# A change to a kernel

A Trainium2 kernel in Tile. Each change is traced through the code before it is run; then its result is given, and at the end why.

## The inputs

From the reference program:

~~~python
D_MODEL = 2048
BATCH = 1
SEQ = 256
DEPTH = 1
DEC_BATCH = 8
DEC_SEQ = 1
PAST_LEN = 2048
PAGE_SIZE = 128
N_META = 16
H_RET = 8
DK_RET = D_MODEL // H_RET
DV_RET = D_MODEL // H_RET
DK_HG = 128
H_HG = D_MODEL // DK_HG
DV_HG = D_MODEL // H_HG
D_FF = ((8 * D_MODEL // 3 + 127) // 128) * 128
CHUNK_RET = 128
CHUNK_HG = 64
N_PROJ = 10
ALPHA = (2 * DEPTH) ** 0.25
BETA = (8 * DEPTH) ** -0.25
LN_EPS = 1e-5
ROPE_BASE = 10000.0
kernel_name = "hybrid_retention_hgrn2_macaron_step"
_drawn_inputs = setup_inputs
def setup_inputs(seed: int = 0) -> dict:
    key = jax.random.key(seed)
    ks = jax.random.split(key, 21)
    f32 = jnp.float32
    sD = D_MODEL ** -0.5
    sF = D_FF ** -0.5
    def nrm(k, shape, scale):
        return jax.random.normal(k, shape, f32) * scale
    return {
        "x_prompt": nrm(ks[0], (BATCH, SEQ, D_MODEL), 1.0),
        "x_sample": nrm(ks[1], (DEC_BATCH, DEC_SEQ, D_MODEL), 1.0),
        "state_ret": nrm(ks[2], (DEPTH, DEC_BATCH, H_RET, DK_RET, DV_RET), 0.5),
        "state_hgrn": nrm(ks[3], (DEPTH, DEC_BATCH, H_HG, DK_HG, DV_HG), 0.5),
        "meta_tokens": nrm(ks[4], (N_META, D_MODEL), 1.0),
        "ln1_g": 1.0 + nrm(ks[5], (DEPTH, D_MODEL), 0.02),
        "ln1_b": nrm(ks[6], (DEPTH, D_MODEL), 0.02),
        "ffn1_w_gate": nrm(ks[7], (DEPTH, D_MODEL, D_FF), sD),
        "ffn1_w_up": nrm(ks[8], (DEPTH, D_MODEL, D_FF), sD),
        "ffn1_w_down": nrm(ks[9], (DEPTH, D_FF, D_MODEL), sF * BETA),
        "w_in": nrm(ks[10], (DEPTH, D_MODEL, N_PROJ * D_MODEL), sD),
        "hgrn_lb_logits": nrm(ks[11], (DEPTH + 1, D_MODEL), 0.1),
        "hgrn_norm_g": 1.0 + nrm(ks[12], (DEPTH, D_MODEL), 0.02),
        "w_out": nrm(ks[13], (DEPTH, D_MODEL, D_MODEL), sD * BETA),
        "ln2_g": 1.0 + nrm(ks[14], (DEPTH, D_MODEL), 0.02),
        "ln2_b": nrm(ks[15], (DEPTH, D_MODEL), 0.02),
        "ffn2_w_gate": nrm(ks[16], (DEPTH, D_MODEL, D_FF), sD),
        "ffn2_w_up": nrm(ks[17], (DEPTH, D_MODEL, D_FF), sD),
        "ffn2_w_down": nrm(ks[18], (DEPTH, D_FF, D_MODEL), sF * BETA),
        "ln3_g": 1.0 + nrm(ks[19], (DEPTH, D_MODEL), 0.02),
        "ln3_b": nrm(ks[20], (DEPTH, D_MODEL), 0.02),
    }
def setup_inputs(seed=0):
    import zlib
    import numpy as np
    out = dict(_drawn_inputs(seed))
    spreads = {}
    factors = {'hgrn_norm_g': 8.0, 'ln2_g': 2.744, 'ln2_b': 2.709, 'ln3_g': 2.912, 'ln3_b': 2.871}
    for name, (base, spread) in spreads.items():
        noise = np.random.default_rng([zlib.crc32(name.encode()), seed]).standard_normal(out[name].shape)
        drawn = base * np.exp(spread * noise) if base else spread * noise
        out[name] = __import__('jax').numpy.asarray(drawn.astype(out[name].dtype))
    for name, factor in factors.items():
        out[name] = (out[name] * factor).astype(out[name].dtype)
    return out
~~~

## The kernel

This version passes the check below. Parts that the changes do not touch are left out, as marked.

~~~python
import math
from contextlib import ExitStack
import numpy as np
import concourse.bass as bass
import concourse.tile as tile
from concourse import mybir
from concourse._compat import with_exitstack
F32 = mybir.dt.float32
F32R = mybir.dt.float32r
U8 = mybir.dt.uint8
AF = mybir.ActivationFunctionType
ALU = mybir.AluOpType
PSUM = bass.MemoryType.PSUM
DRAM = bass.MemoryType.DRAM
P = 128
D = 2048
KC = D // P
DFF = 5504
FC = DFF // P
NMETA, SEQ, NS = 16, 256, 8
LP = NMETA + SEQ
T = LP + NS
TL = T - NMETA
PAST = 2048
HR, HG = 8, 16
ALPHA = 2.0 ** 0.25
EPS = 1e-5
U = 8
WP = P + 4
XP = 296
XH = XP // 2
WARM = 11
PE_CENTRED = 9
EARLY = 3
KSC = 1.0 / 16.0
LEVELS = (1, 2, 4, 8, 16, 32, 64)
MASKED = 4
MASKS = {1: [0], 2: [1, MASKED], 4: [2], 8: [3, MASKED + 1]}
W_LEVEL = 6
SCORES = ((0, 0, SEQ, P), (SEQ, P - NMETA, 2 * P - P + NMETA, P), (2 * SEQ - P + NMETA, SEQ - NMETA, NMETA, LP - 2 * P))
NSC = SCORES[2][0] + SCORES[2][2]
GAMMA = [1.0 - 2.0 ** (-5.0 - h) for h in range(HR)]
def pairs(x):
    return x.rearrange("p (b a) -> p b a", a=2)
def apart(x):
    return x.rearrange("p (b a) -> p a b", a=2)
class Halves:
    def __init__(self, tile, half, n):
        self.parts = tile.rearrange("p (a b) -> p a b", b=half)[:, :, : n // 2]
        self.all = tile.rearrange("p (a b) -> p b a", b=half)
        self.n = n
    def __getitem__(self, cols):
        c0, c1, _ = cols.indices(self.n)
        return self.all[:, c0 // 2 : c1 // 2, :]
def ffn_up_groups():
    g = []
    for m in range(0, FC, 2):
        ms = list(range(m, min(m + 2, FC)))
        g.append([("g", x) for x in ms] + [("u", x) for x in ms])
    return g
def down_groups():
    return [[m] for m in range(KC)]
def out_groups():
    return [[0, 1, 2, 3]] + [[m] for m in range(4, KC)]
QKV_ORDER = ["f", "q_h", "i_h", "q_r", "k_r", "v_r"]
LIVE = {"q_r", "q_h", "g_r", "g_h", "a_r", "a_h"}
PART = {"q_r": 0, "k_r": 1, "v_r": 2, "g_r": 3, "q_h": 4, "f": 5, "i_h": 6, "g_h": 7, "a_r": 8, "a_h": 9}
def qkv_groups(u):
    gs = [[(n, 2 * u), (n, 2 * u + 1)] for n in QKV_ORDER]
    if u == 0:
        gs = [gs[0] + gs[1], gs[2] + gs[3]] + gs[4:]
    return gs
def gate_groups(u):
    gs = []
    for c in (2 * u, 2 * u + 1):
        gs.append([("g_r", c), ("a_r", c)])
        gs.append([("g_h", c), ("a_h", c)])
    return gs
def in_groups():
    gs = qkv_groups(0)
    for u in range(1, HR):
        gs = gs + qkv_groups(u) + gate_groups(u - 1)
    return gs + gate_groups(HR - 1)
def block_order(groups, nk):
    return [(k, m) for g in groups for k in range(nk) for m in g]
@with_exitstack
def trunk(ctx: ExitStack, tc: tile.TileContext, A, O):
    nc = tc.nc
    cst = ctx.enter_context(tc.tile_pool(name="cst", bufs=1))
    xp = ctx.enter_context(tc.tile_pool(name="xp", bufs=1))
    rp = ctx.enter_context(tc.tile_pool(name="rp", bufs=1))
    wp = ctx.enter_context(tc.tile_pool(name="wp", bufs=3))
    ps_a = ctx.enter_context(tc.tile_pool(name="ps_a", bufs=4, space=PSUM))
    ps_m = ctx.enter_context(tc.tile_pool(name="ps_m", bufs=4, space=PSUM))
    drp = ctx.enter_context(tc.tile_pool(name="drp", bufs=2, space=DRAM))
    ctx.enter_context(tc.manual_schedule(engines={mybir.EngineType.PE}))
    def acc_bank(name):
        return ps_a.tile([P, 512], F32, tag="acc", name=name)
    def mx_bank(name):
        return ps_m.tile([P, 512], F32, tag="mx", name=name)
    ident = cst.tile([P, P], F32, tag="ident", name="ident")
    ones = cst.tile([P, P], F32, tag="ones", name="ones")
    ones_r = cst.tile([P, P], F32R, tag="ones_r", name="ones_r")
    eps_l = cst.tile([P, 1], F32, tag="eps_l", name="eps_l")
    eps_h = cst.tile([P, 1], F32, tag="eps_h", name="eps_h")
    lnp = cst.tile([P, 6, KC], F32, tag="lnp", name="lnp")
    lbt = cst.tile([P, 2, KC], F32, tag="lbt", name="lbt")
    ngt = cst.tile([P, KC], F32, tag="ngt", name="ngt")
    lb = cst.tile([P, KC], F32, tag="lb", name="lb")
    olb = cst.tile([P, KC], F32, tag="olb", name="olb")
    dec = cst.tile([P, 3, HR], F32, tag="dec", name="dec")
    msk = cst.tile([P, MASKED + 2, 2 * P], U8, tag="msk", name="msk")
    lnb = cst.tile([P, 2, 2, KC], F32R, tag="lnb", name="lnb")
# ... lines 114 to 117 left out
    def turn(n):
        return tc.high_priority(offset=tc.tile_snap_priority() + 100 * (40 - n))
    def stream(w_dram, turns=False):
        n_units = w_dram.shape[0]
        state = {"u": -1, "j": U, "hi": None, "lo": None}
        def load(u):
            parts = [(0, U, None)]
            if turns and u < KC // 2:
                parts = [(0, U // 2, 1), (U // 2, U, 2)] if u == 0 else [(0, U, 2 * u + 2)]
            raw = wp.tile([P, U, P], F32, tag="raw", name=f"raw{u}", bufs=3)
            hi = wp.tile([P, U, WP], F32R, tag="whi", name=f"whi{u}")[:, :, :P]
            lo = wp.tile([P, U, WP], F32R, tag="wlo", name=f"wlo{u}")[:, :, :P]
            src = w_dram[u].rearrange("p (b c) -> p b c", b=U)
            for j0, j1, n in parts:
                with tc.high_priority() if n is None else turn(n):
                    nc.sync.dma_start(raw[:, j0:j1, :], src[:, j0:j1, :])
                    for j in range(j0, j1, 2 if n == 1 else j1 - j0):
                        jn = j + 2 if n == 1 else j1
                        nc.scalar.copy(hi[:, j:jn, :], raw[:, j:jn, :])
                    nc.vector.tensor_tensor(out=lo[:, j0:j1, :], in0=raw[:, j0:j1, :], in1=hi[:, j0:j1, :].bitcast(F32), op=ALU.subtract)
            return hi, lo
        def block():
            if state["j"] == U:
                state["u"] += 1
                assert state["u"] < n_units
                state["hi"], state["lo"] = load(state["u"])
                state["j"] = 0
            j = state["j"]
            state["j"] += 1
            return state["hi"][:, j, :], state["lo"][:, j, :]
        return block
    def dense(block, nk, outs, xhi, xlo, cols=slice(0, T), hook=None, parts_in_turn=False):
        n = len(outs)
        if isinstance(cols, slice):
            cols = [cols] * n
        for k in range(nk):
# ... lines 154 to 162 left out
            if hook is not None:
                hook(k)
    def split(hi, lo, x):
        if isinstance(hi, Halves):
            hi, lo, x = hi.parts, lo.parts, apart(x)
        nc.scalar.copy(hi, x)
        nc.vector.tensor_tensor(out=lo, in0=x, in1=hi.bitcast(F32), op=ALU.subtract)
    def sums(out, hilo, part=slice(None)):
        for i, x in enumerate(hilo):
            if isinstance(x, Halves):
                o, x = pairs(out), x[:]
            elif len(x.shape) == 3 and x[:, part].shape[1] == 2:
                o, x = pairs(out), x[:, part].rearrange("p a b -> p b a")
            else:
                o, x = out, x[:, part]
            nc.tensor.matmul(o, ones_r, x, start=i == 0, stop=i == 1)
    def mul(out, a, b):
        nc.vector.tensor_tensor(out=out, in0=a, in1=b, op=ALU.mult)
    def bias(b):
        return {} if b is None else {"bias": b}
    def mul_biased(out, o, b, x):
        if b is None:
            mul(out, x, o)
        else:
            nc.vector.scalar_tensor_tensor(out=out, in0=o, scalar=b, in1=x, op0=ALU.add, op1=ALU.mult)
    def add(out, a, b):
        nc.vector.tensor_tensor(out=out, in0=a, in1=b, op=ALU.add)
    def sub(out, a, b):
        nc.vector.tensor_tensor(out=out, in0=a, in1=b, op=ALU.subtract)
    def rsqrt(tile_of, sums, scale, eps):
        v = tile_of("rv")
        r = tile_of("rr")
        t = tile_of("rt")
        nc.scalar.activation(v, sums, AF.Identity, bias=eps, scale=scale)
        nc.scalar.activation(r, v, AF.Abs_reciprocal_sqrt)
        mul(t, r, r)
        nc.vector.scalar_tensor_tensor(out=t, in0=t, scalar=-0.5, in1=v, op0=ALU.mult, op1=ALU.mult)
        nc.vector.scalar_tensor_tensor(out=r, in0=t, scalar=1.5, in1=r, op0=ALU.add, op1=ALU.mult)
        return r
    xh = [None] * KC
    xl = [None] * KC
    def x_tiles(c, which, n=T):
        for x, nm in ((xh, "xh"), (xl, "xl")):
            x[c] = Halves(xp.tile([P, XP], F32R, tag=f"{nm}{c}", name=f"{nm}{which}_{c}"), XH, n)
    def row_tile(name, n=T):
        return rp.tile([P, n], F32, tag=name, name=name)
    class Norm:
        def __init__(self, which, n, whole, lead):
            self.which, self.n, self.whole, self.lead = which, n, whole, lead
            self.g, self.b = lnp[:, 2 * which - 2, :], lnp[:, 2 * which - 1, :]
            self.d, self.dx = [None] * KC, [None] * KC
            self.c, self.waiting = None, []
            if lead:
                self.bs = lnb[:, which - 1]
                split(self.bs[:, 0, :], self.bs[:, 1, :], self.b)
        def parts(self, x, *names):
            hilo = [Halves(rp.tile([P, T], F32R, tag=name, name=name), T // 2, self.n) for name in names]
            split(*hilo, x)
            return hilo
        def row(self, name):
            return row_tile(name)[:, : self.n]
        def residual(self, m, other, op):
            n = self.n
            a = ALPHA if self.whole else 2.0 * ALPHA
            self.dx[m] = dx = row_tile(f"d{m}", T + 2)
            self.d[m] = d = dx[:, :n]
            x0, o = xh[m].n - n, pairs(d)
            nc.vector.scalar_tensor_tensor(out=o, in0=xl[m][x0:].bitcast(F32), scalar=a, in1=pairs(other), op0=ALU.mult, op1=op)
            nc.vector.scalar_tensor_tensor(out=o, in0=xh[m][x0:].bitcast(F32), scalar=a, in1=o, op0=ALU.mult, op1=ALU.add)
            if self.lead:
                nc.gpsimd.memset(dx[:, n : n + 2], 1.0)
        def chunk(self, m, f):
            if self.d[m] is not None:
                add(self.d[m], self.d[m], f)
                self.shifted(m)
                return
            self.residual(m, f, ALU.add)
            if self.c is None:
                self.waiting.append(m)
            else:
                sub(self.d[m], self.d[m], self.c)
                self.shifted(m)
        def ahead(self, m):
            if self.c is not None:
                self.residual(m, self.c, ALU.subtract)
        def shift(self):
            n = self.n
            pc = mx_bank("pc")
            nc.tensor.matmul(pc[:, :n], ones, self.d[0], start=True, stop=True)
            self.c = self.row("lnc")
            nc.scalar.mul(self.c, pc[:, :n], 1.0 / P)
            self.s1, self.s2 = self.row("ls1"), self.row("ls2")
            for m in self.waiting:
                sub(self.d[m], self.d[m], self.c)
                self.shifted(m)
# ... lines 258 to 278 left out
        def stats(self):
            n = self.n
            p1, p2 = mx_bank("p1"), mx_bank("p2")
            sums(p1[:, :n], self.parts(self.s1, "rv", "rr"))
            sums(p2[:, :n], self.parts(self.s2, "rt", "lnq"))
            self.mean = self.row("lnc")
            nc.scalar.mul(self.mean, p1[:, :n], 1.0 / D)
            var = self.row("lnq")
            mul(var, self.mean, self.mean)
            nc.vector.scalar_tensor_tensor(out=var, in0=p2[:, :n], scalar=1.0 / D, in1=var, op0=ALU.mult, op1=ALU.subtract)
            self.r = rsqrt(self.row, var, 1.0, (eps_h if self.whole else eps_l))
        def first(self, block, outs, x0s):
            n = self.n
            def hook(k):
                if k == 5:
                    self.stats()
# ... lines 295 to 302 left out
        def second(self, block, outs, x0s, into=()):
            dense(block, KC, outs, xh, xl, [slice(x0, self.n + 2) for x0 in x0s])
            self.normalise()
            return self.corrected(outs, x0s, into)
        def corrected(self, outs, x0s, into=()):
            ys = []
            for i, (o, x0) in enumerate(zip(outs, x0s)):
                w = self.n - x0
                wgb = rp.tile([P, 2], F32, tag=f"wgb{i}", name="wgb")
# ... lines 312 to 320 left out
        def normalise(self):
            for c in range(KC):
                d, b = self.d[c], self.b[:, c : c + 1]
                x_tiles(c, self.which, self.n)
                nc.scalar.activation(xh[c].parts, apart(d), AF.Identity, bias=b)
                nc.vector.scalar_tensor_tensor(
                    out=xl[c].parts, in0=apart(d), scalar=b, in1=xh[c].parts.bitcast(F32), op0=ALU.add, op1=ALU.subtract)
        def finish(self, out):
# ... lines 329 to 351 left out
            yo = ctx.enter_context(tc.tile_pool(name="yo", bufs=1))
            for c0 in range(0, KC, 2):
                y = yo.tile([P, 2, n], F32, tag=f"y{c0}", name=f"y{c0}")
# ... lines 355 to 365 left out
    def ffn(i, block, w_dn, which, before=None):
        n = T if before is None else TL
        cols = slice(0, n)
        with tc.tile_pool(name=f"h{i}", bufs=1) as hp:
            hh, hl = [None] * FC, [None] * FC
            for gn, grp in enumerate(ffn_up_groups()):
# ... lines 372 to 379 left out
                for j in range(ng):
                    m = grp[j][1]
                    sg = hp.tile([P, n], F32, tag="sg", name=f"sg{m}", bufs=2)
# ... lines 383 to 385 left out
                    hh[m] = Halves(hp.tile([P, n], F32R, tag=f"hh{m}", name=f"hh{m}"), n // 2, n)
                    hl[m] = Halves(hp.tile([P, n], F32R, tag=f"hl{m}", name=f"hl{m}"), n // 2, n)
                    split(hh[m], hl[m], sg)
            if before is not None:
                warm = hp.tile([P, 1], F32, tag="warm", name="warm")
# ... lines 391 to 399 left out
    with tc.tile_pool(name="inp", bufs=2) as ip:
        def tokens(queue, c0, c1):
            x0 = ip.tile([P, c1 - c0, T], F32, tag=f"x0{c0}", name=f"x0{c0}", bufs=1)
            queue.dma_start(x0, A["x"][:, c0:c1, :])
            for c in range(c0, c1):
                x_tiles(c, 0)
                split(xh[c], xl[c], x0[:, c - c0, :])
        pw = mx_bank("pw")
        for _ in range(WARM):
# ... lines 409 to 415 left out
        mf = ip.tile([P, MASKED + 2, 2 * P], F32, tag="mf", name="mf", bufs=1)
        nc.sync.dma_start(mf[:, :MASKED, :], A["msk"])
        for i, mi in enumerate((1, 3)):
            part = ip.tile([P, 1], F32, tag=f"part{i}", name="part", bufs=1)
# ... lines 420 to 435 left out
    with tc.tile_pool(name="yp", bufs=1) as yp:
        def parts(pool, cs):
            for n, x in (("yh", yh), ("yl", yl)):
                for c in cs:
                    x[c] = Halves(pool.tile([P, TL], F32R, tag=f"{n}{c}", name=f"{n}{c}"), TL // 2, TL)
        yh, yl, ys = [None] * KC, [None] * KC, [None] * KC
        parts(yp, range(EARLY))
        with tc.tile_pool(name="mp", bufs=1) as mp:
            rows = {n: (r if isinstance(r, list) else [r]) for n, r in {
                "cos": "d0", "sin": "d1", "gs": ["d2", "d3"], "gt": ["d4", "d5"], "y": "d6", "rot": ["d7", "d8"],
                "sro": "d9", "osh": "d10", "osr": "d11", "T2": "d12", "T4": "d13", "sqh": "ls1", "sq2": "ls2", "kth": ["d14", "d15"], "hhi": "d14", "hlo": "d15", "pr0": "d14", "pr1": "d15", "pr2": "d10", "rhi": "ls2", "rlo": "lnc",
                "sqr": "lnq", "cen": "lnc", "rv": "rv", "rr": "rr", "rt": "rt",
            }.items()}
            def tmp(name, shape=(P, T), bufs=1, dt=F32, tag=None):
                if name in rows:
                    rows[name] = rows[name][1:] + rows[name][:1]
                    return rp.tile(list(shape), dt, tag=rows[name][-1], name=name)
                return mp.tile(list(shape), dt, tag=tag or name, name=name, bufs=bufs)
            mxl = mp.tile([P, KC], F32, tag="mxl", name="mxl")
# ... lines 455 to 485 left out
            def pump(_=None):
                for th in list(threads):
                    th[1] -= 1
                    if th[1] <= 0:
                        th[1] = next(th[0], None)
                        if th[1] is None:
                            threads.remove(th)
            def start(gen, wait):
                threads.append([gen, wait])
            def project(groups):
                for grp in groups:
# ... lines 497 to 511 left out
            def evacuate(n, c0, c1, o0, o1, b0, b1):
# ... lines 513 to 549 left out
                elif n in ("g_r", "g_h"):
# ... lines 551 to 564 left out
                    else:
# ... lines 566 to 568 left out
                        ys[c0] = y if c0 < EARLY else yp.tile([P, TL], F32, tag=f"y{c0}", name=f"y{c0}")
# ... lines 570 to 573 left out
            BLOCKS = ((0, P), (P, P), (2 * P, T - 2 * P))
            def upper_lower_upper(out, x):
                n = x.shape[0]
                nc.scalar.copy(out[:n], x)
                nc.scalar.copy(out[64 : 64 + n], x)
                sub(out[32 : 32 + n], x, out[:n].bitcast(F32))
            def upper_upper_lower(out, x):
                n = x.shape[0]
                nc.scalar.copy(out[:n], x)
                nc.scalar.copy(out[32 : 32 + n], x)
                sub(out[64 : 64 + n], x, out[:n].bitcast(F32))
            def rows_out(src, width, tag):
                scr = drp.tile([NS, width], F32, tag=tag + "d", name=tag + "d")
                nc.sync.dma_start(scr, src)
                return scr
            def alone(qd, q):
                for e in range(2):
                    nc.vector.tensor_copy(qd[:, :, 128 * e + e : 128 * e + 128 : 32], q[:, :, SEQ + 4 * e : SEQ + 4 * e + 4])
            def sample_columns(on, po, os):
                nc.tensor.transpose(po[:, 3 * P :], os, ident)
                nc.vector.tensor_copy(
                    on[:, SEQ:].rearrange("p (e j) -> p e j", e=2), po[:, 3 * P :].rearrange("p (j c) -> p c j", c=32)[:, 0:2, :])
            def mix_hg(u, f, k, q, v):
# ... lines 597 to 600 left out
                Q = tmp("Q", (P, 2, SEQ))
                K = tmp("K", (P, 2, LP))
# ... lines 603 to 610 left out
                def load(h):
                    sms.append(tmp("smh", (P, NS, P), bufs=2))
                    vbs.append(tmp("vbh", (P, NS, P), bufs=2))
                    nc.sync.dma_start(vbs[h], vrow[h].partition_broadcast(P))
                    nc.sync.dma_start(sms[h], A["sg"][2 * u + h])
                hilo = [tmp("prod" + t, (P, 3, SEQ), dt=F32R, tag=t, bufs=2) for t in ("smh", "vbh")]
                for i in range(3):
                    pr = tmp(f"pr{i}", (P, SEQ))
                    if i < 2:
                        mul(pr, q[:, i, :SEQ], k[:, i, NMETA:LP])
                    else:
                        mul(pr.rearrange("p (h c) -> p h c", h=2), Q[:, :, 1::2], K[:, :, NMETA::2])
                    split(hilo[0][:, i], hilo[1][:, i], pr)
                vt = tmp("vth", (P, 2, 2, P))
                vrow = []
                for h in range(2):
                    pt = mx_bank("pt")
                    for b in range(2):
                        nc.tensor.transpose(pt[:, b * P : (b + 1) * P], v[:, h, NMETA + b * P : NMETA + (b + 1) * P], ident)
# ... lines 630 to 633 left out
                    if h:
                        nc.scalar.copy(vsm[:64], x)
                        for c in range(2):
                            vrow.append(rows_out(vsm[32 * c + 24 : 32 * c + 32, :], P, f"vh{c}"))
                            upper_lower_upper(vm[:, c, :], x[32 * c : 32 * c + NMETA])
                    yield 1
                yield 9
                pd = mx_bank("pd")
                sums(pd, hilo, slice(0, 2))
                for h in range(2):
                    nc.vector.tensor_tensor(
                        out=acc[:, 2 * P * h : 2 * P * (h + 1)].rearrange("p (b c) -> p b c", b=2),
                        in0=pd.rearrange("p (b c h) -> p h b c", b=2, h=2)[:, h],
                        in1=ident.unsqueeze(1).to_broadcast([P, 2, P]), op=ALU.mult)
                Tt = f
                for s in LEVELS:
                    if s == 4:
                        for h in range(2):
                            pl = mx_bank("pl")
                            for b in range(2):
                                nc.tensor.matmul(
                                    pl[:, 192 * b : 192 * b + 192], K[:, h, NMETA + b * P : NMETA + b * P + P],
                                    Qm.rearrange("p i (x c) -> p i x c", x=4)[:, :, 2 * h + b, :], start=True, stop=True)
                            for i, (sl, mi) in enumerate(((4, MASKS[4][0]), (8, MASKS[8][0]), (8, MASKS[8][1]))):
                                nc.vector.copy_predicated(
                                    acc[:, 2 * P * h : 2 * P * (h + 1)].rearrange("p (b n t s) -> p b n t s", b=2, t=2, s=sl)[:, :, :, 1, :],
                                    msk[:, mi, :P].rearrange("p (b n s) -> p b n s", b=2, s=sl),
                                    pl[:, :384].rearrange("p (b i n s) -> p b i n s", b=2, i=3, s=sl)[:, :, i])
                    elif s != 8:
                        pl = mx_bank("pl")
                    if s == 1:
                        sums(pl[:, :SEQ], hilo, 2)
                    elif s == 2:
                        sums(pl, hilo)
                    for h in range(2 if s > 8 else 0):
                        for b in range(2):
                            k0, q0, o = NMETA + b * P, b * P, (2 * h + b) * s
                            if s == 64:
                                j = 64 * b
                                nc.tensor.matmul(
                                    pl[j : j + s, h * s : (h + 1) * s], K[:, h, k0 : k0 + s], Q[:, h, q0 + s : q0 + 2 * s],
                                    start=True, stop=True, tile_position=(0, j))
                            else:
                                for j in range(0, P, 2 * s):
                                    nc.tensor.matmul(
                                        pl[j : j + s, o : o + s], K[:, h, k0 + j : k0 + j + s],
                                        Q[:, h, q0 + j + s : q0 + j + 2 * s], start=True, stop=True, tile_position=(0, j))
                    if s == NMETA:
                        Tt = Tt[:, :, 1:]
                    k0 = 0 if s < NMETA else NMETA
                    n = LP - k0
                    nb = n // s
                    m = nb // 2
                    t2 = Tt[:, :, :nb].rearrange("p h (n t) -> p h n t", t=2)
                    kv = K[:, :, k0:].rearrange("p h (n t s) -> p h n t s", t=2, s=s)
                    qv = Q.rearrange("p h (n t s) -> p h n t s", t=2, s=s)
                    mq = SEQ // (2 * s)
                    mul(kv[:, :, :, 0, :], kv[:, :, :, 0, :], t2[:, :, :, 1].unsqueeze(3).to_broadcast([P, 2, m, s]))
                    if s != 4:
                        mul(qv[:, :, :, 1, :], qv[:, :, :, 1, :], t2[:, :, m - mq :, 0].unsqueeze(3).to_broadcast([P, 2, mq, s]))
                    Tn = tmp(f"T{2 * s}", (P, 2, m))
                    mul(Tn, t2[:, :, :, 0], t2[:, :, :, 1])
                    Tt = Tn
                    if s == 1:
                        q4 = Q.rearrange("p h (n t i) -> p h n t i", t=2, i=2)[:, :, :, 1, :]
                        hilo = [tmp("prod" + t, (P, 2, SEQ), dt=F32R, tag=t, bufs=2) for t in ("smh", "vbh")]
                        for j in range(2):
                            pr = tmp(f"pr{j}", (P, SEQ))
                            mul(pr.rearrange("p (h n i) -> p h n i", h=2, i=2), q4,
                                K[:, :, NMETA + j :: 4].unsqueeze(3).to_broadcast([P, 2, SEQ // 4, 2]))
                            split(hilo[0][:, j], hilo[1][:, j], pr)
                    if s == 2:
                        Qm = tmp("Qm", (P, 3, 2 * P), tag="smh", bufs=2)
                        qf = Q.rearrange("p h c -> p (h c)")
                        odd = [qf.rearrange("p (n t s) -> p n t s", t=2, s=sl)[:, :, 1, :] for sl in (4, 8)]
                        nc.scalar.copy(Qm[:, 0, :].rearrange("p (n s) -> p n s", s=4), odd[0])
                        t4 = Tt[:, :, NMETA // 4 :].rearrange("p h (n t) -> p h n t", t=2)[:, :, :, 0]
                        q4 = Q.rearrange("p h (n t s) -> p h n t s", t=2, s=4)[:, :, :, 1, :]
                        mul(q4, q4, t4.unsqueeze(3).to_broadcast([P, 2, 32, 4]))
                        nc.scalar.copy(Qm[:, 1, :].rearrange("p (n s) -> p n s", s=8), odd[1])
                        t4 = Tt[:, :, NMETA // 4 :].rearrange("p h (n t) -> p h n t", t=4)[:, :, :, 1]
                        mul(Qm[:, 2, :].rearrange("p (h n s) -> p h n s", h=2, s=8),
                            Q.rearrange("p h (n t s) -> p h n t s", t=2, s=8)[:, :, :, 1, :],
                            t4.unsqueeze(3).to_broadcast([P, 2, 16, 8]))
                    if s in (4, 8):
                        pass
                    elif s == 64:
                        for b in range(2):
                            nc.scalar.copy(
                                acc[:s, :].rearrange("p (h b n s) -> p h b n s", h=2, b=2, s=s)[:, :, b, 1, :],
                                pl[b * s : (b + 1) * s, : 2 * s].rearrange("p (h s) -> p h s", h=2))
                    elif s >= 16:
                        for j in range(0, 128 // s, 2):
                            nc.scalar.copy(
                                acc[j * s : (j + 1) * s, :].rearrange("p (x n s) -> p x n s", x=4, s=s)[:, :, j + 1, :],
                                pl[j * s : (j + 1) * s, : 4 * s].rearrange("p (x s) -> p x s", x=4))
                    else:
                        x = pl.rearrange("p (c j) -> p j c", j=2) if s == 2 else pl.rearrange("p (j c) -> p j c", j=2)
                        for j, mi in enumerate(MASKS[s]):
                            nc.vector.copy_predicated(
                                acc.rearrange("p (n t s) -> p n t s", t=2, s=s)[:, :, 1, :],
                                msk[:, mi, :].rearrange("p (n s) -> p n s", s=s),
                                x[:, j].rearrange("p (n s) -> p n s", s=s))
                    if s in (16, 32):
                        load(s // 32)
                    if s != 4:
                        yield W_LEVEL + 2 * (s <= 2 or u == 1) + calm
# ... lines 741 to 761 left out
                for h in range(2):
                    S = tmp("Sh", (P, 3, P), bufs=2)
# ... lines 764 to 785 left out
                def outputs(h):
# ... lines 787 to 798 left out
                    return hilo
                def norm(h, hilo):
                    pv = mx_bank("pv")
                    sums(pv[:, :TL], hilo)
                    r = rsqrt(lambda name: tmp(name, (P, TL)), pv[:, :TL], 1.0 / P, eps_h)
                    mul(on[:, h, :], on[:, h, :], r)
# ... lines 805 to 812 left out
            def centre(x):
                np_, n = x.shape[0], x.shape[1]
                m = tmp("cen", (P, n))[:np_]
                nc.vector.tensor_reduce(out=m, in_=x, op=ALU.add, axis=mybir.AxisListType.X)
                nc.vector.tensor_scalar(out=m, in0=m, scalar1=1.0 / 256, scalar2=None, op0=ALU.mult)
                nc.vector.tensor_tensor(out=x, in0=x, in1=m.unsqueeze(2).to_broadcast([np_, n, 256]), op=ALU.subtract)
            def mix_ret(u, q, k, v):
# ... lines 820 to 823 left out
                def load(e):
                    for c in range(2):
                        sms.append(tmp("smr", (P, 4, 256), bufs=4))
                        nc.sync.dma_start(sms[2 * e + c], A["sr"][u, c, :, 4 * e : 4 * e + 4, :])
                load(0)
                NB = BLOCKS[2][1]
# ... lines 830 to 858 left out
                def scores(out, b):
                    _, l0, n, nk = SCORES[b]
                    for c in range(2):
                        nc.tensor.matmul(
                            out[:nk, :n], k[:, c, b * P : b * P + nk], q[:, c, l0 : l0 + n], start=c == 0, stop=c == 1)
                for b in range(2):
                    scores(psc[:, SCORES[b][0] :], b)
                scr = dt
                c2 = SCORES[2][0]
                mul(scr[:, :c2], psc[:, :c2], dt[:, :c2])
                scrs = [scr[:, SCORES[0][0] : SCORES[1][0]], scr[:, SCORES[1][0] : c2], sc2]
                yield 2
                for c in range(2):
                    pst = mx_bank("psr")
                    f = slice(c * P, (c + 1) * P)
                    todo = [(ks[:, i, b, f], vs[:, j, b, :].rearrange("p (c f) -> p c f", c=2)) for b in range(2) for i, j in ((0, 0), (0, 1), (1, 0))]
                    todo.append((ks2[:, c, :], vs2))
# ... lines 876 to 883 left out
                vlast = vt2.rearrange("p c f -> p (c f)")[:NB]
                centre(vlast.unsqueeze(1))
                upper_lower_upper(vs2.rearrange("p c f -> p (c f)"), vlast)
                for e in range(2):
                    vb = tmp("vbr", (P, 4, 256))
                    nc.sync.dma_start(vb, vrow[4 * e : 4 * e + 4, :].partition_broadcast(P))
                    for c in range(2):
                        sm = sms[2 * e + c]
                        nc.scalar.mul(sm, sm, GAMMA[u])
                        for j in range(4):
                            t = LP + 4 * e + j
                            nc.vector.scalar_tensor_tensor(
                                out=sm[:, j, :], in0=vb[:, j, :], scalar=k[:, c, t : t + 1], in1=sm[:, j, :],
                                op0=ALU.mult, op1=ALU.add)
                        nc.sync.dma_start(O["srs"][u, c, :, 4 * e : 4 * e + 4, :], sm)
                    yield 1 + 4 * (1 - e)
                yield 18 + 2 * calm
                pq = mx_bank("pqr")
                scores(pq[:, 256:], 2)
                for e in range(2):
# ... lines 904 to 942 left out
        with tc.tile_pool(name="yq", bufs=1) as yq:
# ... lines 944 to 956 left out
def _pack(order, block):
    n = len(order)
    assert n % U == 0
    out = np.empty((n // U, P, U, P), np.float32)
    for i, (k, m) in enumerate(order):
        out[i // U, :, i % U, :] = block(k, m)
    return out.reshape(n // U, P, U * P)
# ... lines 964 to 982 left out
    msk = np.zeros((P, MASKED, 4, 64), np.float32)
    for li, s in enumerate(LEVELS[:MASKED]):
        nb = np.arange(64) // s
# ... lines 986 to 990 left out
def _features(a):
    a = np.asarray(a)
    return np.ascontiguousarray(np.moveaxis(a.reshape(a.shape[:-1] + (KC, P)), -1, 0))
def _layout(inp):
    I = {k: np.asarray(v) for k, v in inp.items()}
    A = _tables()
# ... lines 997 to 1004 left out
    def blk(w):
        return lambda k, m: w[k * P : (k + 1) * P, m * P : (m + 1) * P]
# ... lines 1007 to 1012 left out
    def in_block(k, m):
        n, c = m
        base = PART[n] * D
        rows = wi[k * P : (k + 1) * P]
        if n in ("q_r", "k_r"):
            h, e = divmod(c, 2)
            return rows[:, base + h * 256 + e : base + (h + 1) * 256 : 2]
        return rows[:, base + c * P : base + (c + 1) * P]
    A["w_in"] = _pack(block_order(in_groups(), KC), in_block)
    return A
_OUTS = {
# ... lines 1024 to 1029 left out
def kernel(**inputs):
# ... lines 1031 to 1034 left out
    A = {
        n: nc.dram_tensor(f"in_{n}", a.shape, mybir.dt.from_np(a.dtype), kind="ExternalInput").ap()
        for n, a in arrays.items()
    }
    O = {n: nc.dram_tensor(f"out_{n}", s, F32, kind="ExternalOutput").ap() for n, s in _OUTS.items()}
# ... lines 1040 to 1050 left out
~~~

## The check

Each version is built for the chip and then run in the instruction-level simulator with its race detector on. The run must end, and the outputs must be finite and agree with the reference within bounds. A version can fail by a data race, a semaphore race, a deadlock, NaN or inf, wrong values, a read of memory that it has not written, or a refusal by the build. The simulator fills memory that was never written with NaN and refuses most reads of bytes that still belong to an earlier tile. Tile gives a tile its slot at its first write; tiles of one tag take their slots in the order in which the code first writes them, while other ready work may be reordered; a deadlock over slots is found when the kernel is built. The race detector takes semaphore waits and drains, with what follows from them, as order. Queue order serves between TensorE's matmuls and transposes, except in the row-tile case below; on another engine it does not order a compute instruction's write after an earlier compute instruction's read, whatever the distance. It also counts as data races, when nothing orders them, two engines on one PSUM bank and 32-partition quadrant, reads included; two matmuls from different row tiles of one tiling mode into one bank and quadrant; and two Pool instructions in which different Q7 cores both read or both write the same 16 partitions, the cores being counted from each operand's start partition. A wait on an engine's compute instruction covers its earlier compute instructions. Most reads of SBUF or PSUM bytes last written under another tensor's name are refused, padding included.

## Change 1, to the kernel above

~~~diff
--- before.py
+++ after.py
@@ -443,7 +443,7 @@
         with tc.tile_pool(name="mp", bufs=1) as mp:
             rows = {n: (r if isinstance(r, list) else [r]) for n, r in {
                 "cos": "d0", "sin": "d1", "gs": ["d2", "d3"], "gt": ["d4", "d5"], "y": "d6", "rot": ["d7", "d8"],
-                "sro": "d9", "osh": "d10", "osr": "d11", "T2": "d12", "T4": "d13", "sqh": "ls1", "sq2": "ls2", "kth": ["d14", "d15"], "hhi": "d14", "hlo": "d15", "pr0": "d14", "pr1": "d15", "pr2": "d10", "rhi": "ls2", "rlo": "lnc",
+                "sro": "d9", "osh": "d10", "osr": "d11", "T2": "d12", "T4": "d13", "sqh": "ls1", "sq2": "ls2", "kth": ["d14", "d15"], "hhi": "d14", "hlo": "d15", "rhi": "ls2", "rlo": "lnc",
                 "sqr": "lnq", "cen": "lnc", "rv": "rv", "rr": "rr", "rt": "rt",
             }.items()}
             def tmp(name, shape=(P, T), bufs=1, dt=F32, tag=None):
@@ -613,14 +613,63 @@
                     vbs.append(tmp("vbh", (P, NS, P), bufs=2))
                     nc.sync.dma_start(vbs[h], vrow[h].partition_broadcast(P))
                     nc.sync.dma_start(sms[h], A["sg"][2 * u + h])
-                hilo = [tmp("prod" + t, (P, 3, SEQ), dt=F32R, tag=t, bufs=2) for t in ("smh", "vbh")]
-                for i in range(3):
-                    pr = tmp(f"pr{i}", (P, SEQ))
-                    if i < 2:
-                        mul(pr, q[:, i, :SEQ], k[:, i, NMETA:LP])
-                    else:
-                        mul(pr.rearrange("p (h c) -> p h c", h=2), Q[:, :, 1::2], K[:, :, NMETA::2])
-                    split(hilo[0][:, i], hilo[1][:, i], pr)
+                Ts = {1: f}
+                def sides(s):
+                    k0 = 0 if s < NMETA else NMETA
+                    m = (LP - k0) // (2 * s)
+                    Tt = Ts[s] if k0 == 0 or s > NMETA else Ts[s][:, :, 1:]
+                    return k0, m, Tt[:, :, : 2 * m].rearrange("p h (n t) -> p h n t", t=2)
+                def scale_k(s):
+                    k0, m, t2 = sides(s)
+                    x = K[:, :, k0:].rearrange("p h (n t s) -> p h n t s", t=2, s=s)[:, :, :, 0, :]
+                    mul(x, x, t2[:, :, :, 1].unsqueeze(3).to_broadcast([P, 2, m, s]))
+                def odd(s):
+                    return Q.rearrange("p h (n t s) -> p h n t s", t=2, s=s)[:, :, :, 1, :]
+                def scale_q(s):
+                    _, m, t2 = sides(s)
+                    n = SEQ // (2 * s)
+                    mul(odd(s), odd(s), t2[:, :, m - n :, 0].unsqueeze(3).to_broadcast([P, 2, n, s]))
+                def join(s):
+                    _, m, t2 = sides(s)
+                    Ts[2 * s] = tmp(f"T{2 * s}", (P, 2, m))
+                    mul(Ts[2 * s], t2[:, :, :, 0], t2[:, :, :, 1])
+                def side_by_side(s):
+                    x = tmp("Qm", (P, 3, 2 * P), tag="smh", bufs=2)
+                    part = lambda i, s: x[:, i, :].rearrange("p (h n s) -> p h n s", h=2, s=s)
+                    nc.scalar.copy(part(0, s), odd(s))
+                    scale_q(s)
+                    nc.scalar.copy(part(1, 2 * s), odd(2 * s))
+                    k0 = NMETA // s
+                    t4 = Ts[s][:, :, k0 : k0 + SEQ // s].rearrange("p h (n t) -> p h n t", t=4)[:, :, :, 1]
+                    mul(part(2, 2 * s), odd(2 * s), t4.unsqueeze(3).to_broadcast([P, 2, SEQ // (4 * s), 2 * s]))
+                    return x
+                def blocks(x, s, own=None):
+                    x = x.rearrange("p i (x j c) -> p i x j c", x=4, j=4)
+                    for h in range(2):
+                        pl = mx_bank("pl")
+                        half = pl.rearrange("p (b c) -> p b c", b=2)
+                        for b in range(2):
+                            for j in range(0, P, 32):
+                                kk = K[:, h, NMETA + b * P + j : NMETA + b * P + j + 32]
+                                o = half[j : j + 32, b, :192].rearrange("p (i c) -> p i c", i=3)[:, :, j // 2 : j // 2 + 16]
+                                nc.tensor.matmul(o, kk, x[:, :, 2 * h + b, j // 32, :], start=True, stop=True, tile_position=(0, j))
+                                if own is not None:
+                                    nc.tensor.matmul(
+                                        half[j : j + 32, b, 192:224], kk, own[:, h, b * P + j : b * P + j + 32],
+                                        start=True, stop=True, tile_position=(0, j))
+                        a = acc[:, 2 * P * h : 2 * P * (h + 1)]
+                        if own is not None:
+                            nc.vector.tensor_tensor(
+                                out=a.rearrange("p (b j c) -> p b j c", b=2, j=4),
+                                in0=half[:, :, 192:224].unsqueeze(2).to_broadcast([P, 2, 4, 32]),
+                                in1=ident.rearrange("p (j c) -> p j c", j=4).unsqueeze(1).to_broadcast([P, 2, 4, 32]), op=ALU.mult)
+                        for i, (sl, mi) in enumerate(((s, MASKS[s][0]), (2 * s, MASKS[2 * s][0]), (2 * s, MASKS[2 * s][1]))):
+                            nc.vector.copy_predicated(
+                                a.rearrange("p (b n t s) -> p b n t s", b=2, t=2, s=sl)[:, :, :, 1, :],
+                                msk[:, mi, :P].rearrange("p (b n s) -> p b n s", b=2, s=sl),
+                                half[:, :, 64 * i : 64 * i + 64].rearrange("p b (n s) -> p b n s", s=sl))
+                join(1)
+                Q1 = side_by_side(1)
                 vt = tmp("vth", (P, 2, 2, P))
                 vrow = []
                 for h in range(2):
@@ -637,35 +686,24 @@
                             vrow.append(rows_out(vsm[32 * c + 24 : 32 * c + 32, :], P, f"vh{c}"))
                             upper_lower_upper(vm[:, c, :], x[32 * c : 32 * c + NMETA])
                     yield 1
-                yield 9
-                pd = mx_bank("pd")
-                sums(pd, hilo, slice(0, 2))
-                for h in range(2):
-                    nc.vector.tensor_tensor(
-                        out=acc[:, 2 * P * h : 2 * P * (h + 1)].rearrange("p (b c) -> p b c", b=2),
-                        in0=pd.rearrange("p (b c h) -> p h b c", b=2, h=2)[:, h],
-                        in1=ident.unsqueeze(1).to_broadcast([P, 2, P]), op=ALU.mult)
-                Tt = f
-                for s in LEVELS:
-                    if s == 4:
-                        for h in range(2):
-                            pl = mx_bank("pl")
-                            for b in range(2):
-                                nc.tensor.matmul(
-                                    pl[:, 192 * b : 192 * b + 192], K[:, h, NMETA + b * P : NMETA + b * P + P],
-                                    Qm.rearrange("p i (x c) -> p i x c", x=4)[:, :, 2 * h + b, :], start=True, stop=True)
-                            for i, (sl, mi) in enumerate(((4, MASKS[4][0]), (8, MASKS[8][0]), (8, MASKS[8][1]))):
-                                nc.vector.copy_predicated(
-                                    acc[:, 2 * P * h : 2 * P * (h + 1)].rearrange("p (b n t s) -> p b n t s", b=2, t=2, s=sl)[:, :, :, 1, :],
-                                    msk[:, mi, :P].rearrange("p (b n s) -> p b n s", b=2, s=sl),
-                                    pl[:, :384].rearrange("p (b i n s) -> p b i n s", b=2, i=3, s=sl)[:, :, i])
-                    elif s != 8:
-                        pl = mx_bank("pl")
-                    if s == 1:
-                        sums(pl[:, :SEQ], hilo, 2)
-                    elif s == 2:
-                        sums(pl, hilo)
-                    for h in range(2 if s > 8 else 0):
+                yield 10 + calm
+                blocks(Q1, 1, q)
+                scale_q(2)
+                join(2)
+                Q4 = side_by_side(4)
+                scale_k(1)
+                scale_k(2)
+                yield 2 * W_LEVEL - 1 + calm
+                blocks(Q4, 4)
+                join(4)
+                for s in (4, 8):
+                    scale_k(s)
+                scale_q(8)
+                join(8)
+                yield W_LEVEL + 4 + 2 * (u == 1) + calm
+                for s in LEVELS[MASKED:]:
+                    pl = mx_bank("pl")
+                    for h in range(2):
                         for b in range(2):
                             k0, q0, o = NMETA + b * P, b * P, (2 * h + b) * s
                             if s == 64:
@@ -678,66 +716,23 @@
                                     nc.tensor.matmul(
                                         pl[j : j + s, o : o + s], K[:, h, k0 + j : k0 + j + s],
                                         Q[:, h, q0 + j + s : q0 + j + 2 * s], start=True, stop=True, tile_position=(0, j))
-                    if s == NMETA:
-                        Tt = Tt[:, :, 1:]
-                    k0 = 0 if s < NMETA else NMETA
-                    n = LP - k0
-                    nb = n // s
-                    m = nb // 2
-                    t2 = Tt[:, :, :nb].rearrange("p h (n t) -> p h n t", t=2)
-                    kv = K[:, :, k0:].rearrange("p h (n t s) -> p h n t s", t=2, s=s)
-                    qv = Q.rearrange("p h (n t s) -> p h n t s", t=2, s=s)
-                    mq = SEQ // (2 * s)
-                    mul(kv[:, :, :, 0, :], kv[:, :, :, 0, :], t2[:, :, :, 1].unsqueeze(3).to_broadcast([P, 2, m, s]))
-                    if s != 4:
-                        mul(qv[:, :, :, 1, :], qv[:, :, :, 1, :], t2[:, :, m - mq :, 0].unsqueeze(3).to_broadcast([P, 2, mq, s]))
-                    Tn = tmp(f"T{2 * s}", (P, 2, m))
-                    mul(Tn, t2[:, :, :, 0], t2[:, :, :, 1])
-                    Tt = Tn
-                    if s == 1:
-                        q4 = Q.rearrange("p h (n t i) -> p h n t i", t=2, i=2)[:, :, :, 1, :]
-                        hilo = [tmp("prod" + t, (P, 2, SEQ), dt=F32R, tag=t, bufs=2) for t in ("smh", "vbh")]
-                        for j in range(2):
-                            pr = tmp(f"pr{j}", (P, SEQ))
-                            mul(pr.rearrange("p (h n i) -> p h n i", h=2, i=2), q4,
-                                K[:, :, NMETA + j :: 4].unsqueeze(3).to_broadcast([P, 2, SEQ // 4, 2]))
-                            split(hilo[0][:, j], hilo[1][:, j], pr)
-                    if s == 2:
-                        Qm = tmp("Qm", (P, 3, 2 * P), tag="smh", bufs=2)
-                        qf = Q.rearrange("p h c -> p (h c)")
-                        odd = [qf.rearrange("p (n t s) -> p n t s", t=2, s=sl)[:, :, 1, :] for sl in (4, 8)]
-                        nc.scalar.copy(Qm[:, 0, :].rearrange("p (n s) -> p n s", s=4), odd[0])
-                        t4 = Tt[:, :, NMETA // 4 :].rearrange("p h (n t) -> p h n t", t=2)[:, :, :, 0]
-                        q4 = Q.rearrange("p h (n t s) -> p h n t s", t=2, s=4)[:, :, :, 1, :]
-                        mul(q4, q4, t4.unsqueeze(3).to_broadcast([P, 2, 32, 4]))
-                        nc.scalar.copy(Qm[:, 1, :].rearrange("p (n s) -> p n s", s=8), odd[1])
-                        t4 = Tt[:, :, NMETA // 4 :].rearrange("p h (n t) -> p h n t", t=4)[:, :, :, 1]
-                        mul(Qm[:, 2, :].rearrange("p (h n s) -> p h n s", h=2, s=8),
-                            Q.rearrange("p h (n t s) -> p h n t s", t=2, s=8)[:, :, :, 1, :],
-                            t4.unsqueeze(3).to_broadcast([P, 2, 16, 8]))
-                    if s in (4, 8):
-                        pass
-                    elif s == 64:
+                    scale_k(s)
+                    scale_q(s)
+                    join(s)
+                    if s == 64:
                         for b in range(2):
                             nc.scalar.copy(
                                 acc[:s, :].rearrange("p (h b n s) -> p h b n s", h=2, b=2, s=s)[:, :, b, 1, :],
                                 pl[b * s : (b + 1) * s, : 2 * s].rearrange("p (h s) -> p h s", h=2))
-                    elif s >= 16:
+                    else:
                         for j in range(0, 128 // s, 2):
                             nc.scalar.copy(
                                 acc[j * s : (j + 1) * s, :].rearrange("p (x n s) -> p x n s", x=4, s=s)[:, :, j + 1, :],
                                 pl[j * s : (j + 1) * s, : 4 * s].rearrange("p (x s) -> p x s", x=4))
-                    else:
-                        x = pl.rearrange("p (c j) -> p j c", j=2) if s == 2 else pl.rearrange("p (j c) -> p j c", j=2)
-                        for j, mi in enumerate(MASKS[s]):
-                            nc.vector.copy_predicated(
-                                acc.rearrange("p (n t s) -> p n t s", t=2, s=s)[:, :, 1, :],
-                                msk[:, mi, :].rearrange("p (n s) -> p n s", s=s),
-                                x[:, j].rearrange("p (n s) -> p n s", s=s))
                     if s in (16, 32):
                         load(s // 32)
-                    if s != 4:
-                        yield W_LEVEL + 2 * (s <= 2 or u == 1) + calm
+                    yield W_LEVEL + 2 * (u == 1) + calm
+                Tt = Ts[2 * LEVELS[-1]]
                 on = tmp("on_h", (P, 2, TL), bufs=2)
                 on_h[u] = on
                 kts = []
~~~

### Trace

1. The diff, hunk by hunk.
 - `rows`: the entries `pr0`, `pr1`, `pr2` go. Tags `d14`, `d15`, `d10` lose these users.
 - First `mix_hg` hunk: the `prod` tiles (tags `smh`, `vbh`) and the `pr` tiles go. New helpers `sides`, `scale_k`, `odd`, `scale_q`, `join`, `side_by_side`, `blocks` come, then `join(1)` and `Q1 = side_by_side(1)`. They touch Q, K, `T2`, tag `smh`, bank `pl`, `acc`, `msk`.
 - Second hunk: bank `pd` and levels 1 to 8 of the loop are replaced by `blocks(Q1, 1, q)`, `scale_q(2)`, `join(2)`, `Q4`, `scale_k(1)`, `scale_k(2)`, `blocks(Q4, 4)` and further scalings.
 - Third hunk: levels 16, 32, 64 keep their matmuls and copies and use the helpers. `Tt` is taken from `Ts[128]`.

2. The `rows` entries. Are `pr0`, `pr1` or `pr2` still called? All `tmp(f"pr{i}")` and `tmp(f"pr{j}")` lines are removed in the same diff, so no printed line looks them up.

3. Shapes in `sides` and `join`.
 - s=1: k0=0, m=272//2=136; `T2` is [P,2,136], 272 floats.
 - s=2: m=68. s=4: m=34. s=8: m=17.
 - s=16: k0=16, m=256//32=8, and `Ts[16][:, :, 1:]` has 16 entries.
 - s=64: m=2, so `Ts[128]` is [P,2,2], the shape that the old loop left in `Tt`.

 `scale_q(4)` takes `t2[:, :, 34-32:, 0]`, 32 entries, matching SEQ//8. The shapes agree.

4. Tag `smh`, bufs=2. `Qm` needs 3*256=768 floats; `smh` is at least NS*P=1024. First writes come in the order Q1, Q4, then `load(0)` at s=16 and `load(1)` at s=32. Q1 is last read by the matmuls of `blocks(Q1, 1, q)`, and `load(0)` follows those. Could the third tile wait on a reader that itself waits on it? Q1's readers need K, Q1, a bank and their turn on TensorE, all traced before `load(0)`, so no cycle arises. No growth of space is visible.

5. Order on K and Q. `blocks(Q1, 1, q)` reads K before `scale_k(1)` writes it, in program order, with PE reading and VectorE writing. The write after read is across engines on tracked tiles, so Tile puts a semaphore there. `Q1` part 0 is copied by ScalarE from `odd(1)`, after which `scale_q(1)` writes the same bytes on VectorE; that too is a tracked dependency.

6. The matmuls of `blocks`. For h=0, b=0, j=0: `kk` is K[:, 0, 16:48], 128 rows by 32 columns; the moving operand `x[:, :, 0, 0, :]` is [128,3,16]; the output is partitions 0:32, columns 0:16, 64:80, 128:144. For b=1, j=32: partitions 32:64, columns 256 + (16:32, 80:96, 144:160). Last, j=96: partitions 96:128, columns 48:64, 112:128, 176:192 of the half. All have row tile 0 and the column tile equals the output's start partition, as the Trainium skill's TensorE page asks for tile positions. No two row tiles meet, so that bank rule is not broken. Each matmul has `start=True` and none accumulates, so clearing has_written over the bank and quadrant loses nothing: the PSUM page says only bits are cleared.

7. The diagonal. `own` writes `half[j : j + 32, b, 192:224]` for each j and b, so columns 192:224 of both halves are written on all 128 partitions. Only VectorE's first operand is in PSUM; `ident` is in SBUF. The product keeps query j+c at key j+c, which is the diagonal, and it fills all of `acc` before the predicated copies.

8. What do the predicated copies read? The data operand is `half[:, :, 64 * i : 64 * i + 64]` on all 128 partitions. Question: has this `pl` written all those bytes? For i=0, b=0:
 - partitions 0:32 have columns 0:16 written, 16:64 not;
 - partitions 32:64 have 16:32 written;
 - partitions 64:96 have 32:48;
 - partitions 96:128 have 48:64.

 So 16 of each 64 columns are written per partition, in each i and b; three quarters are not. The `own` matmuls write 192:224 only. No memset or other write of `pl` exists in `blocks`, and `pl` is a fresh tile from `mx_bank` in each h.

9. Does a line close this? The mask is false off the 32-blocks for levels 1 to 8, so the unwritten values are not copied into `acc`. But the operand itself spans them, and the instruction streams that whole pattern: the mask governs the write. The check refuses most reads of bytes last written under another name or still of an earlier tile. The `mx` banks rotate over four slots, and the `pw`, norm and `pt` tiles used them earlier, so the unwritten columns are either an earlier tile's bytes or never written. The removed code did not have this: its matmuls for levels 4 and 8 wrote `pl[:, 192 * b : 192 * b + 192]` whole, on all 128 partitions, and `sums` wrote the columns read at levels 1 and 2. The read is refused at the first copy of the first `blocks`, u=0, h=0, i=0.

10. Remaining place: the masks of level 2. The old code put the product of key `NMETA + j :: 4`, j=1, under mask `MASKED`, so that mask must name the odd keys. The old level-8 use put the query scaled by the second 4-block's T4 under `MASKED + 1`, which names the first half of the keys. The new s=1 call puts part 2, scaled by `Ts[1]` at index 1 of 4, under mask `MASKED`. That factor belongs to the even keys, since K is unscaled there. With the `part` lines unchanged, level 2 would give the factor to the odd keys, a wrong value. The lines that build `part` are partly left out, but the old use fixes the meaning.

11. Levels 16 to 64 and `load`: same matmuls, same quadrants; `pl` columns read by the ScalarE copies are the ones written. `scale_k(s)` comes after the matmuls, as before. This part holds.

12. Weighing. Two faults: the predicated copy's read of unwritten PSUM columns, met at the first `blocks` on every schedule, and the level-2 mask, which would show only in the final comparison. The first stops the run. The forecast is a refused read of memory that the tile did not write; should the simulator look only at the selected elements, wrong values would follow instead.

Verdict before the run: it reads memory that it has not written, or goes out of bounds (chance of passing: 5 in 100).

### Result

The version read memory that it had not written, or went out of bounds.

~~~text
RuntimeError: Attempt to read data for psum tensor pl_9640 (id: 123) accessed memory that's potentially conflicting with
  - p1_8742 (line 100, id: 109)
  - pj_q_r0_8985 (line 100, id: 113)
~~~

## Trying a fix

Steps 8 and 9 found this: `pl_9640` is the bank of `blocks`, and `p1_8742` and `pj_q_r0_8985` are older tiles whose bytes remain in its unwritten columns. The repair must make copies read written columns only. Step 10's swapped level-2 operands are mended too.

~~~diff
--- before.py
+++ after.py
@@ -652,5 +652,5 @@
                             for j in range(0, P, 32):
                                 kk = K[:, h, NMETA + b * P + j : NMETA + b * P + j + 32]
-                                o = half[j : j + 32, b, :192].rearrange("p (i c) -> p i c", i=3)[:, :, j // 2 : j // 2 + 16]
+                                o = half[j : j + 32, b, :48].rearrange("p (i c) -> p i c", i=3)
                                 nc.tensor.matmul(o, kk, x[:, :, 2 * h + b, j // 32, :], start=True, stop=True, tile_position=(0, j))
                                 if own is not None:
@@ -664,9 +664,12 @@
                                 in0=half[:, :, 192:224].unsqueeze(2).to_broadcast([P, 2, 4, 32]),
                                 in1=ident.rearrange("p (j c) -> p j c", j=4).unsqueeze(1).to_broadcast([P, 2, 4, 32]), op=ALU.mult)
-                        for i, (sl, mi) in enumerate(((s, MASKS[s][0]), (2 * s, MASKS[2 * s][0]), (2 * s, MASKS[2 * s][1]))):
-                            nc.vector.copy_predicated(
-                                a.rearrange("p (b n t s) -> p b n t s", b=2, t=2, s=sl)[:, :, :, 1, :],
-                                msk[:, mi, :P].rearrange("p (b n s) -> p b n s", b=2, s=sl),
-                                half[:, :, 64 * i : 64 * i + 64].rearrange("p b (n s) -> p b n s", s=sl))
+                        for i, (sl, mi) in zip(
+                            (0, 2, 1) if s == 1 else (0, 1, 2),
+                            ((s, MASKS[s][0]), (2 * s, MASKS[2 * s][0]), (2 * s, MASKS[2 * s][1]))):
+                            for b in range(2):
+                                nc.vector.copy_predicated(
+                                    a[:, b * P : (b + 1) * P].rearrange("p (j n t s) -> p j n t s", j=4, t=2, s=sl)[:, :, :, 1, :],
+                                    msk[:, mi, 64 * b : 64 * b + 64].rearrange("p (j n s) -> p j n s", j=4, s=sl),
+                                    half[:, b, 16 * i : 16 * i + 16].rearrange("p (n s) -> p n s", s=sl).unsqueeze(1).to_broadcast([P, 4, 16 // sl, sl]))
                 join(1)
                 Q1 = side_by_side(1)
~~~

Each partition block now fills columns 0:48 of both halves, and every copy reads 16 of them, repeated over four query blocks; the masks keep the block on the diagonal. At level 2 the factored part goes under mask 1, the even keys, and the plain part under `MASKED`, the odd keys. Remaining risks are a refusal of the step-0 operand by `copy_predicated`, and the longer life of `q` and `f` across the yields. A pass is more likely than not. Chance of passing: 72 in 100.

The patched version passed the check.

The pass confirms the two hunks together: no unwritten column is read and the outputs agree. Neither was tested alone, and nothing was run on a chip. The patch cures the fault and keeps the 32-row blocks; it gives up one copy over both `b`, six instead of three per `h`. Matmuls writing `:192` whole would also remove the refused read (not run), losing those blocks; level 2 would still need its pairing mended. Of "the longer life of `q` and `f`", by the printed lines only the reads of `q` newly cross a yield; the removed level 1 already read `f` after `yield 9`, and `scale_k(1)` now reads it after `yield 10 + calm`.

## Why change 1 failed

The rule comes from the stated check: most reads of a tile's bytes that still belong to other tiles are refused, this `copy_predicated`'s included. It is applied to the whole operand, whatever the mask selects. Before the change, each matmul for levels 4 and 8 wrote `pl[:, 192 * b : 192 * b + 192]` on all 128 partitions, and `sums` wrote the columns read at levels 1 and 2, so every column that the copies read belonged to `pl`.

A second rule decides the values: at level 2, the query part scaled by `Ts[1]` belongs to the even keys, and the unscaled part to the odd ones. The removed code scaled the even keys in `K` before it formed the products, and paired `MASKED` with the odd keys. So the scaled part has to go under mask 1 and the unscaled part under `MASKED`.

If the masks are as step 9 reads them, the elements that they choose lie within written blocks, so on a chip the stale columns would likely be discarded unused (not run). The wrong factor at level 2 would reach `acc` on a chip as well.

The trace in hindsight. Steps 8 and 9 decided it. The message names a tile that step 9 did not list, `pj_q_r0`, and settles step 12's doubt: the simulator judges the whole operand rather than the selected elements. That the first copy of the first `blocks` is the one refused stays likely.

Step 10's second fault is not in the patched version, where the sources are taken in the order `(0, 2, 1)` for `s == 1`, so the part scaled by `Ts[1]` goes to mask 1. Its effect on values was not run alone: the refusal came first, and one patch mended both. Step 10, and step 9's claim about where the masks are false, rest on mask lines partly left out; the pass is consistent with both.

To carry over. When matmuls are narrowed to diagonal blocks of a PSUM tile, compare per partition the columns they write with the full operand of every later read, masked copies included. When operands are regrouped for such copies, check also which mask each part is paired with.
